# A change to a kernel

A Trainium2 kernel in Tile. Each change is traced through the code before it is run; then its result is given, and at the end why.

## The inputs

From the reference program:

~~~python
D_MODEL = 1024
BATCH = 1
SEQ = 2048
DEPTH = 1
GRID_W = 64
CTX_LEN = 256
D_MIX = D_MODEL
D_ATTN = D_MIX // 2
D_POOL = D_MIX - D_ATTN
MLA_HEADS = 4
QK_NOPE_DIM = 128
QK_ROPE_DIM = 64
QK_HEAD_DIM = QK_NOPE_DIM + QK_ROPE_DIM
V_HEAD_DIM = D_ATTN // MLA_HEADS
Q_LORA_RANK = 256
KV_LORA_RANK = 128
ROPE_AXIS_DIM = QK_ROPE_DIM // 2
ROPE_BASE = 10000.0
POOL_WINDOWS = (2, 4, 8, 16)
POOL_GROUPS = len(POOL_WINDOWS)
POOL_GROUP_DIM = D_POOL // POOL_GROUPS
Q_BLOCK = 128
NORM_EPS = 1e-6
OFF_CQ = 0
OFF_CKV = OFF_CQ + Q_LORA_RANK
OFF_KR = OFF_CKV + KV_LORA_RANK
OFF_GA = OFF_KR + QK_ROPE_DIM
OFF_PIN = OFF_GA + D_ATTN
OFF_GP = OFF_PIN + D_POOL
D_IN_PROJ = OFF_GP + D_POOL
kernel_name = "hymba_mla_pool_adaln_prefix"
_drawn_inputs = setup_inputs
def setup_inputs(seed: int = 0) -> dict:
    key = jax.random.key(seed)
    ks = jax.random.split(key, 20)
    f32 = jnp.float32
    nrm = lambda k, shape, s: jax.random.normal(k, shape, f32) * s
    return {
        "x": nrm(ks[0], (BATCH, SEQ, D_MODEL), 1.0),
        "c": nrm(ks[1], (BATCH, D_MODEL), 1.0),
        "ctx": nrm(ks[2], (BATCH, CTX_LEN, D_MODEL), 1.0),
        "c_ctx": nrm(ks[3], (D_MODEL,), 1.0),
        "w_mod": nrm(ks[4], (DEPTH, D_MODEL, 3 * D_MODEL), 0.5 * D_MODEL ** -0.5),
        "b_mod": nrm(ks[5], (DEPTH, 3 * D_MODEL), 0.02),
        "norm_g": 1.0 + nrm(ks[6], (DEPTH, D_MODEL), 0.1),
        "w_in": nrm(ks[7], (DEPTH, D_MODEL, D_IN_PROJ), D_MODEL ** -0.5),
        "q_lora_g": 1.0 + nrm(ks[8], (DEPTH, Q_LORA_RANK), 0.1),
        "w_uq": nrm(ks[9], (DEPTH, Q_LORA_RANK, MLA_HEADS * QK_HEAD_DIM), Q_LORA_RANK ** -0.5),
        "kv_lora_g": 1.0 + nrm(ks[10], (DEPTH, KV_LORA_RANK), 0.1),
        "w_ukv": nrm(ks[11], (DEPTH, KV_LORA_RANK, MLA_HEADS * (QK_NOPE_DIM + V_HEAD_DIM)), KV_LORA_RANK ** -0.5),
        "q_norm_g": 1.0 + nrm(ks[12], (DEPTH, QK_HEAD_DIM), 0.1),
        "k_norm_g": 1.0 + nrm(ks[13], (DEPTH, QK_HEAD_DIM), 0.1),
        "w_pool": nrm(ks[14], (DEPTH, POOL_GROUPS, POOL_GROUP_DIM, POOL_GROUP_DIM), POOL_GROUP_DIM ** -0.5),
        "pool_scale": 1.0 + nrm(ks[15], (DEPTH, D_POOL), 0.1),
        "w_out": nrm(ks[16], (DEPTH, D_MIX, D_MODEL), D_MIX ** -0.5),
    }
def setup_inputs(seed=0):
    import zlib
    import numpy as np
    out = dict(_drawn_inputs(seed))
    spreads = {}
    factors = {'ctx': 8.0,
     'c_ctx': 8.0,
     'b_mod': 5.518,
     'norm_g': 2.944,
     'q_lora_g': 8.0,
     'w_uq': 4.885,
     'kv_lora_g': 8.0,
     'q_norm_g': 8.0,
     'k_norm_g': 8.0,
     'pool_scale': 4.402}
    for name, (base, spread) in spreads.items():
        noise = np.random.default_rng([zlib.crc32(name.encode()), seed]).standard_normal(out[name].shape)
        drawn = base * np.exp(spread * noise) if base else spread * noise
        out[name] = __import__('jax').numpy.asarray(drawn.astype(out[name].dtype))
    for name, factor in factors.items():
        out[name] = (out[name] * factor).astype(out[name].dtype)
    return out
~~~

## The kernel

This version passes the check below.

~~~python
from contextlib import ExitStack
import concourse.bass as bass
import concourse.tile as tile
from concourse import mybir
from concourse.masks import make_identity
from concourse._compat import with_exitstack
F32 = mybir.dt.float32
F32R = mybir.dt.float32r
AF = mybir.ActivationFunctionType
ALU = mybir.AluOpType
AX = mybir.AxisListType
S, L, D = 2048, 256, 1024
KT = D // 128
H = 4
DN, DR, DV = 128, 64, 128
DQK = DN + DR
QR = 256
NTOK = 448
HB = 256
NKEY = L + S
NJ = NKEY // 128
EPS = 1e-6
SCALE = DQK ** -0.5
KW, VW = 768, 1152
CHUNKS = ((0, 512), (512, 512), (1024, 512), (1536, 512), (2048, 256))
G_A, G_PIN, G_P = 448, 960, 1472
@with_exitstack
def tile_hybrid_block(ctx: ExitStack, tc: tile.TileContext, x, c, cx, c_ctx, w_mod, b_mod, norm_g,
                      w_in, q_lora_g, w_uq, kv_lora_g, w_ukv, q_norm_g, k_norm_g, w_pool,
                      pool_scale, w_out, rope_t, edge_t, out):
    nc = tc.nc
    x, cx, out = x[0], cx[0], out[0]
    w_mod, w_in, w_uq, w_ukv, w_pool, w_out = (w[0] for w in (w_mod, w_in, w_uq, w_ukv, w_pool, w_out))
    b_mod, norm_g, q_lora_g, kv_lora_g = b_mod[0], norm_g[0], q_lora_g[0], kv_lora_g[0]
    q_norm_g, k_norm_g, pool_scale, c = q_norm_g[0], k_norm_g[0], pool_scale[0], c[0]
    cst = ctx.enter_context(tc.tile_pool(name="cst", bufs=1))
    sb = ctx.enter_context(tc.tile_pool(name="sb", bufs=1))
    sm = ctx.enter_context(tc.tile_pool(name="sm", bufs=3))
    ps = ctx.enter_context(tc.tile_pool(name="ps", bufs=1, space=bass.MemoryType.PSUM))
    dr = ctx.enter_context(tc.tile_pool(name="dr", bufs=1, space=bass.MemoryType.DRAM))
    BUFS = {"W": 5, "B": 8, "M": 6, "T": 10, "U": 5}
    PBUFS = {"A": 5, "X": 2, "O": 1}
    uid = [0]
    def nm(s):
        uid[0] += 1
        return f"{s}{uid[0]}"
    def st(tag, shape, dt=F32):
        return sb.tile([128] + list(shape), dt, tag=tag, bufs=BUFS[tag], name=nm(tag))
    def pt(tag, cols=512):
        return ps.tile([128, cols], F32, tag=tag, bufs=PBUFS[tag], name=nm("p" + tag))
    def small(n, tag):
        return sm.tile([128, n], F32, tag=tag, name=nm(tag))
    def split(src, hi, lo):
        nc.scalar.activation(out=hi, in_=src, func=AF.Copy)
        nc.vector.tensor_tensor(out=lo, in0=src, in1=hi.bitcast(F32), op=ALU.subtract)
    def rsqrt_mean(ssq, n, k, tag):
        t = small(k, tag + "m")
        nc.vector.tensor_scalar(out=t, in0=ssq, scalar1=1.0 / n, scalar2=EPS, op0=ALU.mult, op1=ALU.add)
        r = small(k, tag + "r")
        nc.gpsimd.tensor_tensor(out=r, in0=t, in1=nhalf[:, :k], op=ALU.pow)
        return r
    kd = dr.tile([H, 3, 128, 3, KW], F32, name="kd")
    vd = dr.tile([H, 2, 128, 2, VW], F32, name="vd")
    qd = dr.tile([H, 128, S], F32, name="qd")
    qrd = dr.tile([2, 128, S], F32, name="qrd")
    gad = dr.tile([H, 128, S], F32, name="gad")
    brd = dr.tile([2, H, 128, S], F32, name="brd")
    gated = dr.tile([D], F32, name="gated")
    rvd = dr.tile([16, 512], F32, name="rvd")
    ident = cst.tile([128, 128], F32, name="ident")
    make_identity(nc, ident)
    nhalf = cst.tile([128, 8], F32, name="nhalf")
    nc.vector.memset(nhalf, -0.5)
    junk = cst.tile([128, D], mybir.dt.bfloat16, name="junk")
    ones = cst.tile([128, 1], F32, name="ones")
    nc.vector.memset(ones, 1.0)
    def to_cols(vecs, name):
        rows = st("T", [128])
        n = 0
        for v in vecs:
            k = v.shape[0] // 128
            nc.sync.dma_start(out=rows[n:n + k, :], in_=v.rearrange("(a b) -> a b", b=128))
            n += k
        p = pt("X")
        nc.tensor.transpose(p[:, :n], rows[0:n, :], ident[0:n, 0:n])
        col = cst.tile([128, n], F32, name=name)
        nc.vector.tensor_copy(out=col, in_=p[:, :n])
        return col
    ccol = to_cols((c, c_ctx), "ccol")
    sc = cst.tile([128, 16], F32, name="sc")
    nc.scalar.activation(out=sc, in_=ccol, func=AF.Silu)
    half_src = {"c": (cx, 0)}
    for i in range(8):
        half_src[i] = (x, i * HB)
    xt = {}
    def load_x(hf):
        src, t0 = half_src[hf]
        t = st("B", [2, D])
        xt[hf] = t
        for k in range(2):
            nc.sync.dma_start(out=t[:, k], in_=src[t0 + k * 128:t0 + (k + 1) * 128, :])
            ssq = small(1, "xs")
            nc.scalar.activation(out=junk, in_=t[:, k], func=AF.Square, accum_out=ssq)
            r = rsqrt_mean(ssq, D, 1, "x")
            nc.vector.tensor_scalar(out=t[:, k], in0=t[:, k], scalar1=r, scalar2=None, op0=ALU.mult)
    scv = sc.rearrange("p (s k) -> p k s", k=KT)
    mcols = []
    for part in (1, 0):
        mp = [pt("A") for _ in range(2)]
        for k2 in range(KT // 2):
            wr = st("B", [2, D])
            nc.sync.dma_start(out=wr, in_=w_mod[k2 * 256:(k2 + 1) * 256, part * D:(part + 1) * D].rearrange("(k p) n -> p k n", p=128))
            for kk in range(2):
                k = 2 * k2 + kk
                for n in range(2):
                    nc.tensor.matmul(mp[n][0:2, :], lhsT=scv[:, k, :], rhs=wr[:, kk, n * 512:(n + 1) * 512],
                                     start=(k == 0), stop=(k == KT - 1))
        if part:
            load_x(0)
        mrow = st("M", [D])
        nc.scalar.copy(out=mrow[0:2, 0:512], in_=mp[0][0:2, :])
        nc.vector.tensor_copy(out=mrow[0:2, 512:1024], in_=mp[1][0:2, :])
        mc = pt("X")
        mcv = mc[:, 0:16].rearrange("p (k s) -> p k s", s=2)
        for k in range(KT):
            nc.tensor.transpose(mcv[:, k, :], mrow[0:2, k * 128:(k + 1) * 128], ident[0:2, 0:2])
        if part:
            col = to_cols((norm_g, b_mod, q_lora_g, kv_lora_g, q_norm_g[0:128], k_norm_g[0:128], pool_scale), "col")
            normc, bmc = col[:, 0:8], col[:, 8:32]
            qlc, kvlc, psc = col[:, 32:34], col[:, 34:35], col[:, 37:41]
        modc = cst.tile([128, KT, 2], F32, name=f"modc{part}")
        nc.vector.tensor_tensor(out=modc, in0=mcv, in1=bmc[:, part * 8:part * 8 + 8].unsqueeze(2).broadcast_to([128, KT, 2]),
                                op=ALU.add)
        mcols.append(modc)
    ac, shc = cst.tile([128, KT, 2], F32, name="ac"), mcols[1]
    nc.vector.scalar_tensor_tensor(out=ac, in0=mcols[0], scalar=1.0, in1=normc.unsqueeze(2).broadcast_to([128, KT, 2]),
                                   op0=ALU.add, op1=ALU.mult)
    FORDER = [(f, g) for g in range(H) for f in (G_PIN, G_P, G_A)]
    wq = []
    def load_w(n):
        f, g = FORDER[n % 12]
        raw = st("M", [KT, 128])
        nc.sync.dma_start(out=raw, in_=w_in[:, f + g * 128:f + (g + 1) * 128].rearrange("(k p) n -> p k n", p=128))
        w = st("B", [2, KT, 128], F32R)
        split(raw, w[:, 0], w[:, 1])
        wq.append(w)
    load_w(0)
    load_x(1)
    wth = [st("B", [2304], F32R) for _ in range(2)]
    wtl = st("W", [4608], F32R)
    wtok = [[w[:, 0:1792].rearrange("p (k n) -> p k n", k=4) for w in wth],
            [wtl[:, i * 1792:(i + 1) * 1792].rearrange("p (k n) -> p k n", k=4) for i in range(2)]]
    ukv = [[w[:, 1792:2304] for w in wth], [wtl[:, 3584 + i * 512:4096 + i * 512] for i in range(2)]]
    for kk in range(4):
        raw = st("M", [2, NTOK])
        nc.sync.dma_start(out=raw, in_=w_in[kk * 256:(kk + 1) * 256, 0:NTOK].rearrange("(k p) n -> p k n", p=128))
        k0 = kk % 2 * 2
        split(raw, wtok[0][kk // 2][:, k0:k0 + 2, :], wtok[1][kk // 2][:, k0:k0 + 2, :])
    uw_ = st("W", [4608], F32R)
    uq = [uw_[:, i * 1536:(i + 1) * 1536].rearrange("p (k n) -> p k n", k=2) for i in range(2)]
    wp_ = st("M", [2, H, 128], F32R)
    wph, wpl = wp_[:, 0], wp_[:, 1]
    raw = st("M", [H, 128])
    nc.sync.dma_start(out=raw, in_=w_pool.rearrange("g c d -> c g d"))
    split(raw, wph, wpl)
    raw = st("M", [H * 256])
    nc.sync.dma_start(out=raw, in_=w_ukv)
    nc.vector.tensor_scalar(out=raw, in0=raw, scalar1=kvlc, scalar2=None, op0=ALU.mult)
    for i in range(2):
        split(raw[:, i * 512:(i + 1) * 512], ukv[0][i], ukv[1][i])
    for k in range(2):
        raw = st("M", [H * DQK])
        nc.sync.dma_start(out=raw, in_=w_uq[k * 128:(k + 1) * 128, :])
        nc.vector.tensor_scalar(out=raw, in0=raw, scalar1=qlc[:, k:k + 1], scalar2=None, op0=ALU.mult)
        split(raw, uq[0][:, k, :], uq[1][:, k, :])
    gqk = cst.tile([128, 1], F32, name="gqk")
    nc.vector.tensor_tensor(out=gqk, in0=col[:, 35:36], in1=col[:, 36:37], op=ALU.mult)
    edge = cst.tile([128, 4, 16], F32, name="edge")
    nc.sync.dma_start(out=edge, in_=edge_t.partition_broadcast(128))
    gr = cst.tile([128, 2, 2, DR], F32, name="gr")
    for i, g in ((0, q_norm_g), (1, k_norm_g)):
        nc.sync.dma_start(out=gr[:, i, 0], in_=g[DN:].partition_broadcast(128))
        a, b = (gr[:, i, j].rearrange("p (a b c) -> p a b c", a=2, b=2) for j in range(2))
        for j in range(2):
            nc.vector.tensor_copy(out=b[:, :, j], in_=a[:, :, 1 - j])
    kg = gr[:, 1, 0]
    hT = {}
    def prod(hf):
        if hf not in xt:
            load_x(hf)
        t = xt.pop(hf)
        si = 1 if hf == "c" else 0
        hw = st("W", [2, KT, HB], F32R)
        hi, lo = hw[:, 0], hw[:, 1]
        hT[hf] = (hi, lo)
        for k2 in range(KT // 2):
            p = pt("X")
            pv = p.rearrange("p (k n) -> p k n", k=2)
            for kk in range(2):
                for k in range(2):
                    kt = k2 * 2 + kk
                    nc.tensor.transpose(pv[:, kk, k * 128:(k + 1) * 128], t[:, k, kt * 128:(kt + 1) * 128], ident)
            h = st("T", [2, HB])
            for kk in range(2):
                kt = k2 * 2 + kk
                nc.vector.tensor_scalar(out=h[:, kk, :], in0=pv[:, kk, :], scalar1=ac[:, kt, si:si + 1],
                                        scalar2=shc[:, kt, si:si + 1], op0=ALU.mult, op1=ALU.add)
            split(h, hi[:, k2 * 2:k2 * 2 + 2, :], lo[:, k2 * 2:k2 * 2 + 2, :])
            yield
    def tok(hf, k):
        hi, lo = hT[hf]
        is_c = hf == "c"
        c0 = QR if is_c else 0
        if not is_c:
            cs = st("U", [2, DR])
            nc.sync.dma_start(out=cs, in_=rope_t[hf * 2 + k])
            tab = st("U", [4, DR])
            nc.gpsimd.tensor_tensor(out=tab.rearrange("p (a b) d -> p a b d", a=2), in0=gr,
                                    in1=cs.unsqueeze(1).broadcast_to([128, 2, 2, DR]), op=ALU.mult)
        if True:
            j = k if is_c else 2 + hf * 2 + k
            t0 = 0 if is_c else hf * HB + k * 128
            ksl = slice(k * 128, (k + 1) * 128)
            p = pt("A")
            n = 0
            for kt in range(KT):
                wh, wl = (w[kt // 4][:, kt % 4, c0:NTOK] for w in wtok)
                for a, b in ((hi, wh), (hi, wl), (lo, wh)):
                    nc.tensor.matmul(p[:, c0:NTOK], lhsT=a[:, kt, ksl], rhs=b, start=(n == 0), stop=(n == 23))
                    n += 1
            u = st("T", [NTOK])
            nc.scalar.copy(out=u[:, c0:NTOK], in_=p[:, c0:NTOK])
            ssq = small(3, "us")
            for i, (a, b) in enumerate(((0, 256), (256, 384), (384, 448))):
                if i or not is_c:
                    nc.scalar.activation(out=junk[:, a:b], in_=u[:, a:b], func=AF.Square, accum_out=ssq[:, i:i + 1])
            rkv = rsqrt_mean(ssq[:, 1:2], 128, 1, "kv")
            nc.vector.tensor_scalar(out=u[:, 256:384], in0=u[:, 256:384], scalar1=rkv, scalar2=None, op0=ALU.mult)
            kr = sm.tile([128, DR], F32, tag="krp", bufs=2, name=nm("kr"))
            if is_c:
                nc.gpsimd.tensor_tensor(out=kr, in0=u[:, 384:448], in1=kg, op=ALU.mult)
            else:
                rq = rsqrt_mean(ssq[:, 0:1], QR, 1, "cq")
                nc.vector.tensor_scalar(out=u[:, 0:256], in0=u[:, 0:256], scalar1=rq, scalar2=None, op0=ALU.mult)
                kr2 = sm.tile([128, DR], F32, tag="krq", bufs=2, name=nm("kr2"))
                nc.gpsimd.tensor_tensor(out=kr, in0=u[:, 384:448], in1=tab[:, 2, :], op=ALU.mult)
                uv = u[:, 384:448].rearrange("p (a b c) -> p a b c", a=2, b=2)
                sv = tab[:, 3, :].rearrange("p (a b c) -> p a b c", a=2, b=2)
                kv2 = kr2.rearrange("p (a b c) -> p a b c", a=2, b=2)
                for b in range(2):
                    nc.gpsimd.tensor_tensor(out=kv2[:, :, b, :], in0=uv[:, :, 1 - b, :], in1=sv[:, :, b, :], op=ALU.mult)
                nc.gpsimd.tensor_tensor(out=kr, in0=kr, in1=kr2, op=ALU.add)
            yield
            first = 2 if is_c else 0
            tp = pt("X")
            for i in range(first, 3):
                nc.tensor.transpose(tp[:, i * 128:(i + 1) * 128], u[:, i * 128:(i + 1) * 128], ident)
            lh, ll = st("T", [3, 128], F32R), st("T", [3, 128], F32R)
            tv = tp[:, 0:384].rearrange("p (i n) -> p i n", i=3)
            split(tv[:, first:], lh[:, first:], ll[:, first:])
            yield
            kvp = [pt("A") for _ in range(2)]
            for b in range(2):
                for n, (a, w) in enumerate(((lh, 0), (lh, 1), (ll, 0))):
                    nc.tensor.matmul(kvp[b], lhsT=a[:, 2, :], rhs=ukv[w][b],
                                     start=(n == 0), stop=(n == 2))
            sk = small(H, "sk")
            vh, vl = st("T", [H, 128], F32R), st("T", [H, 128], F32R)
            kn = st("T", [H, 128])
            krs = st("U", [H, DR])
            for b in range(2):
                v4 = kvp[b].rearrange("p (h n) -> p h n", h=2)
                for i in range(2):
                    nc.scalar.activation(out=junk[:, 0:128], in_=v4[:, i, 0:128], func=AF.Square,
                                         accum_out=sk[:, 2 * b + i:2 * b + i + 1])
                split(v4[:, :, 128:256], vh[:, 2 * b:2 * b + 2, :], vl[:, 2 * b:2 * b + 2, :])
            nc.vector.tensor_scalar(out=sk, in0=sk, scalar1=ssq[:, 2:3], scalar2=None, op0=ALU.add)
            rk = rsqrt_mean(sk, DQK, H, "k")
            for b in range(2):
                v4 = kvp[b].rearrange("p (h n) -> p h n", h=2)
                nc.vector.tensor_tensor(out=kn[:, 2 * b:2 * b + 2, :], in0=v4[:, :, 0:128],
                                        in1=rk[:, 2 * b:2 * b + 2].unsqueeze(2).broadcast_to([128, 2, 128]),
                                        op=ALU.mult)
            nc.vector.tensor_tensor(out=krs, in0=kr.unsqueeze(1).broadcast_to([128, H, DR]),
                                    in1=rk.unsqueeze(2).broadcast_to([128, H, DR]), op=ALU.mult)
            kt_, ksl2 = j // 6, slice((j % 6) * 128, (j % 6 + 1) * 128)
            vt_, vsl = j // 9, slice((j % 9) * 128, (j % 9 + 1) * 128)
            nc.sync.dma_start(out=vd[:, vt_, :, 0, vsl].rearrange("h p n -> p h n"), in_=vh.bitcast(F32))
            nc.sync.dma_start(out=vd[:, vt_, :, 1, vsl].rearrange("h p n -> p h n"), in_=vl.bitcast(F32))
            if not is_c:
                qs = st("M", [H, DQK])
                qsf = qs.rearrange("p h n -> p (h n)")
                sqq = small(H, "sq")
                for b in range(2):
                    qp = pt("A")
                    n = 0
                    for i in range(2):
                        for a, w in ((lh, 0), (lh, 1), (ll, 0)):
                            nc.tensor.matmul(qp[:, 0:384], lhsT=a[:, i, :], rhs=uq[w][:, i, b * 384:(b + 1) * 384],
                                             start=(n == 0), stop=(n == 5))
                            n += 1
                    nc.scalar.copy(out=qsf[:, b * 384:(b + 1) * 384], in_=qp[:, 0:384])
                for h in range(H):
                    nc.scalar.activation(out=junk[:, 0:DQK], in_=qs[:, h, :], func=AF.Square, accum_out=sqq[:, h:h + 1])
                rq = rsqrt_mean(sqq, DQK, H, "q")
                nc.vector.tensor_tensor(out=qs, in0=qs, in1=rq.unsqueeze(2).broadcast_to([128, H, DQK]), op=ALU.mult)
                m1 = st("U", [H, DR])
                m2 = st("U", [H, DR])
                nc.gpsimd.tensor_tensor(out=m1, in0=qs[:, :, DN:], in1=tab[:, 0:1, :].broadcast_to([128, H, DR]),
                                        op=ALU.mult)
                for a in range(2):
                    for b in range(2):
                        o = a * 32 + b * 16
                        s = DN + a * 32 + (1 - b) * 16
                        nc.gpsimd.tensor_tensor(out=m2[:, :, o:o + 16], in0=qs[:, :, s:s + 16],
                                                in1=tab[:, 1:2, o:o + 16].broadcast_to([128, H, 16]), op=ALU.mult)
                nc.gpsimd.tensor_tensor(out=m1, in0=m1, in1=m2, op=ALU.add)
            yield
            tp = pt("X")
            for h in range(H):
                nc.tensor.transpose(tp[:, h * 128:(h + 1) * 128], kn[:, h, :], ident)
            kh, kl = st("T", [H, 128], F32R), st("T", [H, 128], F32R)
            khf, tpf = kh.rearrange("p h n -> p (h n)"), kl.rearrange("p h n -> p (h n)")
            nc.scalar.activation(out=khf, in_=tp, func=AF.Identity, scale=gqk)
            nc.vector.scalar_tensor_tensor(out=tpf, in0=tp, scalar=gqk, in1=khf.bitcast(F32),
                                           op0=ALU.mult, op1=ALU.subtract)
            nc.sync.dma_start(out=kd[:, kt_, :, 0, ksl2].rearrange("h p n -> p h n"), in_=kh.bitcast(F32))
            nc.sync.dma_start(out=kd[:, kt_, :, 1, ksl2].rearrange("h p n -> p h n"), in_=kl.bitcast(F32))
            tp = pt("X")
            for i in range(2):
                nc.tensor.transpose(tp[:, i * 128:(i + 1) * 128],
                                    krs[:, 2 * i:2 * i + 2, :].rearrange("p h n -> p (h n)"), ident)
            rh, rl = st("U", [2, 128], F32R), st("U", [2, 128], F32R)
            split(tp[:, 0:256].rearrange("p (i n) -> p i n", i=2), rh, rl)
            for b in range(2):
                for r, t in ((0, rh), (64, rl)):
                    nc.sync.dma_start(out=kd[b::2, kt_, r:r + 64, 2, ksl2].rearrange("h p n -> p h n"),
                                      in_=t[b * 64:(b + 1) * 64].bitcast(F32))
            if is_c:
                return
            tp = pt("X")
            for h in range(H):
                nc.tensor.transpose(tp[:, h * 128:(h + 1) * 128], qs[:, h, 0:DN], ident)
            qo = st("T", [H, 128])
            nc.scalar.copy(out=qo.rearrange("p h n -> p (h n)"), in_=tp)
            nc.sync.dma_start(out=qd[:, :, t0:t0 + 128].rearrange("h p n -> p h n"), in_=qo)
            tp = pt("X")
            for i in range(2):
                nc.tensor.transpose(tp[:, i * 128:(i + 1) * 128],
                                    m1[:, 2 * i:2 * i + 2, :].rearrange("p h n -> p (h n)"), ident)
            qro = st("U", [2, 128])
            nc.vector.tensor_copy(out=qro, in_=tp[:, 0:256].rearrange("p (i n) -> p i n", i=2))
            nc.sync.dma_start(out=qrd[:, :, t0:t0 + 128].rearrange("h p n -> p h n"), in_=qro)
    pinc = cst.tile([128, H, 16], F32, name="pinc")
    nc.vector.memset(pinc, 0.0)
    gpc = cst.tile([128, H, 8], F32, name="gpc")
    nc.vector.memset(gpc, 0.0)
    def feat_mm(n, halves, got):
        if n + 1 < 48:
            load_w(n + 1)
        w = wq.pop(0)
        p = pt("A")
        for i, hf in enumerate(halves):
            hi, lo = hT[hf]
            m = 0
            for kt in range(KT):
                for a, b in ((0, hi), (0, lo), (1, hi)):
                    nc.tensor.matmul(p[:, i * HB:(i + 1) * HB], lhsT=w[:, a, kt, :], rhs=b[:, kt, :],
                                     start=(m == 0), stop=(m == 23))
                    m += 1
            if i == 0:
                yield
        got.append(p)
    def feat(b):
        halves = (2 * b, 2 * b + 1)
        t0 = b * 512
        last = t0 + 512 == S
        o0 = max(t0 - 8, 0)
        o1 = S if last else t0 + 504
        a, e = o0 - t0 + 16, o1 - t0 + 16
        for g in range(H):
            got = []
            pin = st("T", [536])
            nc.gpsimd.tensor_copy(out=pin[:, 0:16], in_=pinc[:, g, :])
            yield from feat_mm(b * 12 + g * 3, halves, got)
            nc.scalar.copy(out=pin[:, 16:528], in_=got.pop())
            if last:
                nc.gpsimd.memset(pin[:, 528:536], 0.0)
            else:
                nc.gpsimd.tensor_copy(out=pinc[:, g, :], in_=pin[:, 512:528])
            rng = {g + 1: (a, e)}
            for m in range(g + 1, 1, -1):
                hh = 2 ** (m - 2)
                rng[m - 1] = (rng[m][0] - hh, rng[m][1] + hh)
            cur = pin
            for m in range(1, g + 2):
                lo_, hi_ = rng[m]
                nxt = st("T", [536])
                dl, dh = (1, 0) if m == 1 else (2 ** (m - 2), 2 ** (m - 2))
                nc.vector.tensor_tensor(out=nxt[:, lo_:hi_], in0=cur[:, lo_ - dl:hi_ - dl],
                                        in1=cur[:, lo_ + dh:hi_ + dh], op=ALU.add)
                cur = nxt
            if b == 0:
                nc.vector.tensor_tensor(out=cur[:, 16:24], in0=cur[:, 16:24], in1=edge[:, g, 0:8], op=ALU.mult)
            if last:
                nc.vector.tensor_tensor(out=cur[:, 520:528], in0=cur[:, 520:528], in1=edge[:, g, 8:16], op=ALU.mult)
            nc.vector.scalar_tensor_tensor(out=cur[:, a:e], in0=cur[:, a:e], scalar=1.0 / 2 ** (g + 1),
                                           in1=pin[:, a:e], op0=ALU.mult, op1=ALU.subtract)
            ph, pl = st("T", [536], F32R), st("T", [536], F32R)
            split(cur[:, a:e], ph[:, a:e], pl[:, a:e])
            yield
            gp = st("T", [520])
            nc.gpsimd.tensor_copy(out=gp[:, 0:8], in_=gpc[:, g, :])
            yield from feat_mm(b * 12 + g * 3 + 1, halves, got)
            nc.scalar.activation(out=gp[:, 8:520], in_=got.pop(), func=AF.Silu)
            if not last:
                nc.gpsimd.tensor_copy(out=gpc[:, g, :], in_=gp[:, 512:520])
            yield
            yield from feat_mm(b * 12 + g * 3 + 2, halves, got)
            ga = st("T", [512])
            nc.scalar.activation(out=ga, in_=got.pop(), func=AF.Silu)
            nc.sync.dma_start(out=gad[g, :, t0:t0 + 512], in_=ga)
            n0 = a
            while n0 < e:
                n1 = e if e - n0 <= 512 else n0 + 260
                pp = pt("O")
                for n, (w, r) in enumerate(((wph, ph), (wph, pl), (wpl, ph))):
                    nc.tensor.matmul(pp[:, 0:n1 - n0], lhsT=w[:, g, :], rhs=r[:, n0:n1],
                                     start=(n == 0), stop=(n == 2))
                bo = st("T", [512])
                nc.vector.scalar_tensor_tensor(out=bo[:, 0:n1 - n0], in0=pp[:, 0:n1 - n0], scalar=psc[:, g:g + 1],
                                               in1=gp[:, n0 - 8:n1 - 8], op0=ALU.mult, op1=ALU.mult)
                nc.sync.dma_start(out=brd[1, g, :, t0 + n0 - 16:t0 + n1 - 16], in_=bo[:, 0:n1 - n0])
                n0 = n1
            yield
    def gate_row():
        acc = st("M", [D])
        for k in range(KT):
            yield
            wr = st("M", [D])
            nc.sync.dma_start(out=wr, in_=w_mod[k * 128:(k + 1) * 128, 2 * D:3 * D])
            if k == 0:
                nc.vector.tensor_scalar(out=acc, in0=wr, scalar1=sc[:, 0:1], scalar2=None, op0=ALU.mult)
            else:
                nc.vector.scalar_tensor_tensor(out=acc, in0=wr, scalar=sc[:, k:k + 1], in1=acc,
                                               op0=ALU.mult, op1=ALU.add)
        yield
        g = st("M", [D])
        bm = st("M", [D])
        nc.sync.dma_start(out=bm[0:1, :], in_=b_mod[2 * D:3 * D].unsqueeze(0))
        for n in range(2):
            p = pt("X")
            nc.tensor.matmul(p[0:1, :], lhsT=ones, rhs=acc[:, n * 512:(n + 1) * 512], start=True, stop=True)
            nc.vector.tensor_tensor(out=g[0:1, n * 512:(n + 1) * 512], in0=p[0:1, :],
                                    in1=bm[0:1, n * 512:(n + 1) * 512], op=ALU.add)
        nc.sync.dma_start(out=gated.unsqueeze(0), in_=g[0:1, :])
    def run(*gens):
        for g in gens:
            for _ in g:
                pass
    def side(items):
        for it in items:
            if callable(it):
                it()
                yield
            else:
                yield from it()
    AT = (0, 1, 3, 5)
    KV_AT, ATT_AT, ATT_N = 76, 88, 3
    TOK_AT = dict(zip([(hf, k) for hf in (0, 1, "c", 2, 3, 4, 5, 6, 7) for k in range(2)],
                      (0, 4, 8, 12, 16, 20, 25, 30, 35, 40, 49, 54, 59, 64, 72, 75, 78, 81)))
    PROD_AT = {"c": (4, 2), 2: (20, 1), 4: (40, 2), 6: (64, 2)}
    GATE_AT = (30, 2)
    plan = {}
    for key, s0 in TOK_AT.items():
        g = tok(*key)
        for d in AT:
            plan.setdefault(s0 + d, []).insert(0, g)
    for hf, (s0, d) in PROD_AT.items():
        g = prod(hf)
        for i in range(4):
            plan.setdefault(s0 + d * i, []).append(g)
    g = gate_row()
    for i in range(10):
        plan.setdefault(GATE_AT[0] + GATE_AT[1] * i, []).append(g)
    K, V, qop = {}, {}, {}
    def load_k(h, tiles):
        for i in tiles:
            t = st("B", [3, KW], F32R)
            nc.sync.dma_start(out=t.bitcast(F32), in_=kd[h, i])
            K.setdefault(h, []).append(t)
    def load_v(h, tiles=(0, 1)):
        for i in tiles:
            t = st("B", [2, VW], F32R)
            nc.sync.dma_start(out=t.bitcast(F32), in_=vd[h, i])
            V.setdefault(h, []).append(t)
    qraw = {}
    def load_q(blk):
        h, qb = blk
        qn, qr = st("T", [512]), st("T", [512])
        rsl = slice(qb * 32, (qb + 1) * 32)
        nc.sync.dma_start(out=qn.rearrange("p (n r) -> p n r", n=16),
                          in_=qd[h].rearrange("p (n r) -> p n r", n=16)[:, :, rsl])
        r0 = (h % 2) * 64
        for i in range(2):
            nc.sync.dma_start(out=qr[i * 64:(i + 1) * 64, :].rearrange("p (n r) -> p n r", n=16),
                              in_=qrd[h // 2, r0:r0 + 64].rearrange("p (n r) -> p n r", n=16)[:, :, rsl])
        qraw[blk] = (qn, qr)
    def split_q(blk):
        h, qb = blk
        qn, qr = qraw.pop(blk)
        t = qslot[(h * 4 + qb) % 2]
        for a, raw in ((0, qn), (2, qr)):
            v = raw.rearrange("p (s n i r) -> p s i n r", s=2, n=4, i=2)
            tv = t.rearrange("p a (s i n r) -> p a s i n r", s=2, n=4, i=2)
            for s in range(2):
                split(v[:, s], tv[:, a, s], tv[:, a + 1, s])
        qop[blk] = t
    qslot, tbuf, pbuf = [], [], []
    blocks = [(h, qb) for h in range(H) for qb in range(4)]
    TP, RS = {}, {}
    def ksegs(c0, w):
        segs = []
        while w:
            i, o = divmod(c0, KW)
            n = min(w, KW - o)
            segs.append((i, o, n))
            c0, w = c0 + n, w - n
        return segs
    def scores(p, i):
        blk = blocks[p // 2]
        kt, q = K[blk[0]], qop[blk]
        q0 = (p % 2) * 256 + i * 128
        qs = slice(q0, q0 + 128)
        if i == 0:
            if p < 2:
                tbuf.append(st("W", [4, 2, NJ, 32]))
            TP[p] = tbuf[p % 2]
        mx = small(8, "mx")
        sp = []
        for n, (c0, w) in enumerate(CHUNKS):
            b = pt("A" if n < 4 else "X")
            s0 = 0
            for ki, o, sn in ksegs(c0, w):
                for m, (a, c) in enumerate(((0, 0), (0, 1), (1, 0), (2, 2), (3, 2))):
                    nc.tensor.matmul(b[:, s0:s0 + sn], lhsT=q[:, a, qs], rhs=kt[ki][:, c, o:o + sn],
                                     start=(m == 0), stop=(m == 4))
                s0 += sn
            nc.vector.reduce_max(mx[:, n:n + 1], b[:, :w], axis=AX.X)
            sp.append(b)
            if n < 4:
                yield
        ng = small(1, "nm")
        nc.vector.reduce_max(ng, mx[:, 0:5], axis=AX.X)
        nc.vector.tensor_scalar(out=ng, in0=ng, scalar1=-SCALE, scalar2=None, op0=ALU.mult)
        rs = small(5, f"rs{p % 2}{i}")
        for n, (c0, w) in enumerate(CHUNKS):
            e = st("T", [512])
            nc.scalar.activation(out=e[:, :w], in_=sp[n][:, :w], func=AF.Exp, bias=ng, scale=SCALE,
                                 accum_out=rs[:, n:n + 1])
            j0, j1 = c0 // 128, (c0 + w) // 128
            nc.vector.transpose(TP[p][:, :, i, j0:j1, :].rearrange("p q j b -> p j q b"),
                                e[:, :w].rearrange("p (j q b) -> p j q b", q=4, b=32))
        RS.setdefault(p // 2, []).append(rs)
        yield
    PT = {}
    def shuffle(p):
        src = TP.pop(p)
        if p < 2:
            pbuf.append(st("W", [4, 2, NJ, 32]))
        dst = pbuf[p % 2]
        for iq in range(4):
            for jq in range(4):
                nc.sync.dma_start(out=dst[32 * jq:32 * jq + 32, iq], in_=src[32 * iq:32 * iq + 32, jq])
        PT[p] = dst
    O = {}
    def pv(p):
        blk = blocks[p // 2]
        if p % 2 == 0:
            O[p // 2] = pt("O")
        o = O[p // 2][:, (p % 2) * 256:(p % 2) * 256 + 256]
        src = PT.pop(p).rearrange("p q i j b -> p (q i) j b")
        ts = []
        def halves(j2):
            t = st("M", [2, 2, 8, 32], F32R)
            s2 = src[:, :, 2 * j2:2 * j2 + 2, :].rearrange("p x j b -> p j x b")
            nc.scalar.activation(out=t[:, 0], in_=s2, func=AF.Copy)
            eng = nc.vector if j2 == 4 else nc.gpsimd
            eng.tensor_tensor(out=t[:, 1], in0=s2, in1=t[:, 0].bitcast(F32), op=ALU.subtract)
            ts.append(t)
        for j2 in range(NJ // 2):
            if j2 == 0:
                halves(0)
                halves(1)
            if j2 + 2 < NJ // 2:
                halves(j2 + 2)
            t = ts.pop(0)
            for jj in range(2):
                j = 2 * j2 + jj
                v = V[blk[0]][j // 9]
                vsl = slice((j % 9) * 128, (j % 9 + 1) * 128)
                for m, (a, c) in enumerate(((0, 0), (1, 0), (0, 1))):
                    nc.tensor.matmul(o, lhsT=v[:, a, vsl], rhs=t[:, c, jj], start=(j == 0 and m == 0),
                                     stop=(j == NJ - 1 and m == 2))
            yield
    def norm(n):
        h, qb = blocks[n]
        s4 = small(4, "s4")
        for i in range(4):
            nc.vector.reduce_sum(s4[:, i:i + 1], RS[n][i], axis=AX.X)
        nc.vector.reciprocal(out=s4, in_=s4)
        b = pt("X")
        nc.tensor.transpose(b[0:4, 0:128], s4, ident)
        rr = sm.tile([4, 128], F32, tag="rr", bufs=2, name=nm("rr"))
        nc.vector.tensor_copy(out=rr, in_=b[0:4, 0:128])
        nc.sync.dma_start(out=rvd[n].rearrange("(s n i r) -> s i n r", s=2, n=4, i=2)[0],
                          in_=rr[0:2].rearrange("i (n r) -> i n r", n=4))
        nc.sync.dma_start(out=rvd[n].rearrange("(s n i r) -> s i n r", s=2, n=4, i=2)[1],
                          in_=rr[2:4].rearrange("i (n r) -> i n r", n=4))
        rb = st("T", [512])
        nc.sync.dma_start(out=rb, in_=rvd[n].partition_broadcast(128))
        ga = st("T", [512])
        nc.sync.dma_start(out=ga, in_=gad[h, :, qb * 512:(qb + 1) * 512])
        nc.gpsimd.tensor_tensor(out=ga.rearrange("p (r n) -> p r n", n=16),
                                in0=ga.rearrange("p (r n) -> p r n", n=16),
                                in1=rb.rearrange("p (n r) -> p r n", n=16), op=ALU.mult)
        return ga
    def finish(n, gau):
        h, qb = blocks[n]
        br = st("T", [512])
        nc.vector.tensor_tensor(out=br.rearrange("p (r n) -> p r n", n=16),
                                in0=O.pop(n).rearrange("p (n r) -> p r n", n=16),
                                in1=gau.rearrange("p (r n) -> p r n", n=16), op=ALU.mult)
        nc.sync.dma_start(out=brd[0, h, :, qb * 512:(qb + 1) * 512], in_=br)
    wo = []
    def out_weights():
        for k2 in range(4):
            raw = st("B", [2, D])
            nc.sync.dma_start(out=raw, in_=w_out[k2 * 256:(k2 + 1) * 256, :].rearrange("(k p) n -> p k n", p=128))
            w = st("W", [2, 2, D], F32R)
            split(raw, w[:, 0], w[:, 1])
            wo.append(w)
    NP = 2 * len(blocks)
    def pv_all():
        for p in range(NP):
            if p % 2:
                gau = norm(p // 2)
            yield from pv(p)
            if p % 2:
                finish(p // 2, gau)
    LAG, PER = 22, 10
    pg = pv_all()
    def attn():
        done = 0
        for p in range(NP):
            if p % 2 == 0 and p // 2 + 1 < len(blocks):
                load_q(blocks[p // 2 + 1])
            gc = p * PER
            h = p // 8 + 1
            if h < H and p % 8 in (4, 5, 6):
                load_k(h, (p % 8 - 4,))
            for i in range(2):
                for _ in scores(p, i):
                    gc += 1
                    if gc % 20 == 15 and p // 2 + 1 < len(blocks):
                        split_q(blocks[p // 2 + 1])
                    while done < (gc - LAG) * 9 / PER:
                        next(pg)
                        done += 1
                    yield
            shuffle(p)
            if h < H and p % 8 == 7:
                load_v(h)
    run(prod(0), prod(1))
    load_x("c")
    load_x(2)
    at = attn()
    step = 0
    for b in range(4):
        if b:
            run(prod(2 * b + 1))
            if b < 3:
                load_x(2 * b + 2)
        for _ in feat(b):
            for g in plan.pop(step, ()):
                next(g, None)
            if step == KV_AT:
                load_k(0, (0, 1))
                load_v(0, (0,))
            if step == ATT_AT:
                load_k(0, (2,))
                load_q(blocks[0])
                load_v(0, (1,))
                qw = st("W", [2, 4, 512], F32R)
                qslot.extend(qw[:, i] for i in range(2))
                split_q(blocks[0])
            if step >= ATT_AT:
                for _ in range(ATT_N):
                    next(at)
            step += 1
    for _ in at:
        pass
    out_weights()
    for _ in pg:
        pass
    gb = st("M", [D])
    nc.sync.dma_start(out=gb, in_=gated.partition_broadcast(128))
    for t2 in range(8):
        t0 = t2 * HB
        br = st("B", [8, HB])
        nc.sync.dma_start(out=br, in_=brd[:, :, :, t0:t0 + HB].rearrange("a h p n -> p (a h) n"))
        bh, bl = st("B", [8, HB], F32R), st("B", [8, HB], F32R)
        split(br, bh, bl)
        for k in range(2):
            xr = st("M", [D])
            nc.sync.dma_start(out=xr, in_=x[t0 + k * 128:t0 + (k + 1) * 128, :])
            ksl = slice(k * 128, (k + 1) * 128)
            for n in range(2):
                nsl = slice(n * 512, (n + 1) * 512)
                b = pt("A")
                m = 0
                for kt in range(8):
                    w = wo[kt // 2]
                    for a, c in ((bh, 0), (bh, 1), (bl, 0)):
                        nc.tensor.matmul(b, lhsT=a[:, kt, ksl], rhs=w[:, c, kt % 2, nsl], start=(m == 0), stop=(m == 23))
                        m += 1
                o = st("T", [512])
                nc.vector.tensor_tensor(out=o, in0=b, in1=gb[:, nsl], op=ALU.mult)
                nc.gpsimd.tensor_tensor(out=xr[:, nsl], in0=o, in1=xr[:, nsl], op=ALU.add)
            nc.sync.dma_start(out=out[t0 + k * 128:t0 + (k + 1) * 128, :], in_=xr)
_INS = ['x', 'c', 'ctx', 'c_ctx', 'w_mod', 'b_mod', 'norm_g', 'w_in', 'q_lora_g', 'w_uq', 'kv_lora_g',
        'w_ukv', 'q_norm_g', 'k_norm_g', 'w_pool', 'pool_scale', 'w_out']
_TABS = ('rope_t', 'edge_t')
def _shape_tables():
    import numpy as np
    row = np.repeat(np.arange(S // 64, dtype=np.float32), 64)
    colp = np.tile(np.arange(64, dtype=np.float32), S // 64)
    inv = np.float32(10000.0) ** (-np.arange(16, dtype=np.float32) / np.float32(16))
    ar, ak = row[:, None] * inv, colp[:, None] * inv
    ang = np.concatenate([ar, ar, ak, ak], axis=-1).astype(np.float32)
    cos, sin = np.cos(ang).astype(np.float32), np.sin(ang).astype(np.float32)
    sin[:, 0:16] *= -1
    sin[:, 32:48] *= -1
    rope = np.stack([cos, sin], axis=1).reshape(16, 128, 2, DR)
    edge = np.ones((4, 16), np.float32)
    t = np.concatenate([np.arange(8), np.arange(S - 8, S)])
    for g in range(4):
        w = 2 ** (g + 1)
        cnt = np.clip(t - w // 2 + w, 0, S) - np.clip(t - w // 2, 0, S)
        edge[g] = (np.float32(w) / cnt.astype(np.float32)).astype(np.float32)
    return [np.ascontiguousarray(a) for a in (rope, edge.reshape(64))]
def kernel(**inputs):
    import numpy as _np
    import concourse.bacc as _bacc
    import concourse.tile as _tile
    from concourse import mybir as _mybir
    from concourse.bass_utils import run_bass_kernel_spmd as _run
    nc = _bacc.Bacc("TRN2", target_bir_lowering=False, num_devices=1, dynamic_dma_scratch_size=1024)
    arrays, args = {}, []
    vals = [(n, _np.ascontiguousarray(inputs[n])) for n in _INS]
    vals += list(zip(_TABS, _shape_tables()))
    for name, a in vals:
        arrays[f"in_{name}_dram"] = a
        args.append(nc.dram_tensor(f"in_{name}_dram", a.shape, _mybir.dt.from_np(a.dtype), kind="ExternalInput").ap())
    args.append(nc.dram_tensor("out_0_dram", (1, S, D), F32, kind="ExternalOutput").ap())
    with _tile.TileContext(nc, schedule_with_timeline_sim=True) as tc:
        tile_hybrid_block(tc, *args)
    r = _run(nc, [arrays], core_ids=[0])
    return r.results[0]["out_0_dram"]
~~~

## The check

Each version is built for the chip and then run in the instruction-level simulator with its race detector on. The run must end, and the outputs must be finite and agree with the reference within bounds. A version can fail by a data race, a semaphore race, a deadlock, NaN or inf, wrong values, a read of memory that it has not written, or a refusal by the build. The simulator fills memory that was never written with NaN and refuses most reads of bytes that still belong to an earlier tile. Tile gives a tile its slot at its first write; tiles of one tag take their slots in the order in which the code first writes them, while other ready work may be reordered; a deadlock over slots is found when the kernel is built.

## Change 1, to the kernel above

~~~diff
--- before.py
+++ after.py
@@ -466,10 +466,10 @@
             else:
                 yield from it()
     AT = (0, 1, 3, 5)
-    KV_AT, ATT_AT, ATT_N = 76, 88, 3
+    KV_AT, Q_AT, ATT_AT, ATT_N = 76, 83, 86, 3
     TOK_AT = dict(zip([(hf, k) for hf in (0, 1, "c", 2, 3, 4, 5, 6, 7) for k in range(2)],
-                      (0, 4, 8, 12, 16, 20, 25, 30, 35, 40, 49, 54, 59, 64, 72, 75, 78, 81)))
-    PROD_AT = {"c": (4, 2), 2: (20, 1), 4: (40, 2), 6: (64, 2)}
+                      (0, 4, 8, 12, 16, 20, 25, 30, 35, 40, 48, 52, 56, 60, 66, 70, 73, 76)))
+    PROD_AT = {"c": (4, 2), 2: (20, 1), 4: (40, 2), 6: (60, 2)}
     GATE_AT = (30, 2)
     plan = {}
     for key, s0 in TOK_AT.items():
@@ -687,7 +687,7 @@
             if step == KV_AT:
                 load_k(0, (0, 1))
                 load_v(0, (0,))
-            if step == ATT_AT:
+            if step == Q_AT:
                 load_k(0, (2,))
                 load_q(blocks[0])
                 load_v(0, (1,))
~~~

### Trace

1. Hunks, in order.
- Constants: `Q_AT` = 83 is new; `ATT_AT` goes from 88 to 86.
- `TOK_AT`: (4,0) to (7,1) move to 48, 52, 56, 60, 66, 70, 73, 76.
- `PROD_AT[6]`: (64,2) becomes (60,2). This touches tag W (`hw`) and `hT[6]`.
- The block with `load_k(0, (2,))`, `load_q`, `load_v` and `qw` moves to step 83 (tags B, T, W). Attention starts at 86 (tags A, X, T, W, O, M, and later B).

2. Step numbers. Each `g` of `feat` yields six times: three inside `feat_mm`, three outside. That is 24 per `b`, so b=3 is steps 72 to 95 and its g=3 is 90 to 95. For g=3, the third `feat_mm` gets its `p` after step 93's plan work and before step 94's.

3. Do the moved loads read DRAM already written? `AT = (0, 1, 3, 5)` puts the last stage of (7,1) at 81. K tile 2 (j 12 to 17) is loaded at 83. At 76 K tiles 0 and 1 need j < 12, so hf ≤ 4, written by 57. V tile 1 needs `vd` writes from step 79. These close.

4. Is `hT[6]` whole when tok(6,0) reads it? `prod(6)` runs at 60, 62, 64, 66, one `k2` each; kt 6 and 7 are written at 66. `plan.setdefault(s0 + d, []).insert(0, g)` puts tok first, and `plan.setdefault(s0 + d * i, []).append(g)` puts prod last. At 66 tok(6,0) runs its whole `for kt in range(KT)` with `lhsT=a[:, kt, ksl]` before k2=3 writes. Previously the last write was at 70 and the read at 72. So kt 6 and 7 are read before this tile's write: a fault in the simulated run, if the build finishes.

5. Tag W, five slots, during attention. `wtl` and `uw_` have their last reads at 79 (third stage of tok(7,1)), so they are free. `hT[6]`, `hT[7]`, `qw` (83), `tbuf[0]` and `pbuf[0]` fill five. `tbuf[1]` is the sixth, and waits until `hT[6]` or `hT[7]` ends, which needs matmuls of the third g=3 `feat_mm`.

6. When does `tbuf[1]` get its first write? `scores` yields five times, and its transposes come just before the fifth. With three calls per step from 86, calls 13 to 15 fall at step 90, so `scores(1,0)` asks for `tbuf[1]` there. Calls 16 to 18 are at 91, 19 to 21 at 92, 22 to 24 at 93. Its five `e` tiles stay held in tag T until the transposes run.

7. Tag T, ten slots. `qn`, `qr` of `load_q(blocks[1])` are freed by `split_q` at gc = 15. Then g=3's `pin`, the `nxt` chain, `ph`, `pl` and `gp` pass: at most five stuck `e` plus a few, within ten as the chain drains. Left held are five `e`, `ph`, `pl`, `gp` (until the `pp` work before step 95): eight. `scores(1,1)` at call 20 asks for five more `e`; two fit. Its third Exp waits for an old `e`, hence for `tbuf[1]`.

8. Tag A, five banks. `scores(1,1)` chunks 0 and 1 drain into the two `e` tiles; chunks 2 and 3 keep two banks. Calls 21 to 24 ask for four A tiles for `scores(2,0)`: three fit, the fourth waits. Only then, before step 94, does the third `feat_mm` ask for `p = pt("A")`, behind that fourth tile in tag order.

9. Can any release break this? The fourth A needs a bank from `scores(1,1)` chunk 2 or 3, or from `scores(2,0)`. The first needs a T slot; the second has its Exps after chunk 4 and its `e` tiles behind the stuck ones in T. `ph`, `pl`, `gp` end only at `pp`, later in code, whose `pp` is itself behind `O[0]`: `(gc - LAG) * 9 / PER` first exceeds 0 at gc = 23, now step 93. T waits for W, W for `hT[6]`/`hT[7]`, they for `p`, `p` for A, A for T: a cycle. Reordering other ready work does not alter the tag order.

10. Does the count agree with the passing version? From 88, call 15 is at 92 and calls 16 to 18 at 93. The third `feat_mm` then follows three A tiles of `scores(1,1)`, making four of five, so `hT` is released. gc = 23 comes at 95, after the last `pp`. The old start fits; the new one does not.

11. Ranking. The slot cycle is met while the kernel is built. The early read of `hT[6]` kt 6 and 7 (step 4) is certain in program order but would be met only in a simulated run. The expected first failure is a deadlock over slots, with the stale read next.

Verdict before the run: it deadlocks (chance of passing: 2 in 100).

### Result

The version deadlocked.

~~~text
DeadlockException: Deadlock detected!
Tile W1217_6616 (needed by I-6696, InstStreamTranspose from kernel.py::562) is waiting for a slot of tag 'W' of pool 'sb' (bufs=5); all of that tag's slots are held by W1001_5396, W1165_6266, W1181_6382, W1216_6599, W855_4620.
Tile T1255_6840 (needed by I-6841, InstActivation from kernel.py::559) is waiting for a slot of tag 'T' of pool 'sb' (bufs=10); all of that tag's slots are held by T1230_6694, T1231_6697, T1232_6700, T1233_6703, T1234_6706, T1239_6753, T1240_6754, T1245_6784, T1253_6834, T1254_6837.
Tile B1426_7893 (needed by I-7894, InstDMACopy from kernel.py::490) is waiting for a slot of tag 'B' of pool 'sb' (bufs=8); all of that tag's slots are held by B1093_5868, B1094_5870, B1095_5872, B1161_6257, B1164_6264, B1247_6788, B1345_7421, B1383_7644.
Tile pA1269_6939 (needed by I-6940, InstMatmult from kernel.py::546) is waiting for a slot of tag 'A' of pool 'ps' (bufs=5); all of that tag's slots are held by pA1244_6777, pA1249_6816, pA1262_6872, pA1263_6904, pA1264_6916.
Tile pO1287_7080 (needed by I-7081, InstMatmult from kernel.py::428) is waiting for a slot of tag 'O' of pool 'ps' (bufs=1); all of that tag's slots are held by pO1265_6923.
Tile pX1295_7126 (needed by I-7127, InstMatmult from kernel.py::546) is waiting for a slot of tag 'X' of pool 'ps' (bufs=2); all of that tag's slots are held by pX1250_6823, pX1272_6980.
If the tiles on a line above must be live at the same time, raise bufs= for their tag or give some of them another tag.
  line 766, in kernel: with _tile.TileContext(nc, schedule_with_timeline_sim=True) as tc:
~~~

## Trying a fix

Steps 6 to 9 found the cycle: W1217_6616 is `tbuf[1]`, T1255_6840 a stuck `e`, pA1269_6939 the fourth `scores(2,0)` bank. Step 4 adds `hT[6]`'s early read. Repair: at most 22 calls by step 94 (bank for `p`, last `pp` before `O[0]`), and `prod(6)` complete before 66.

~~~diff
--- before.py
+++ after.py
@@ -470,5 +470,5 @@
     TOK_AT = dict(zip([(hf, k) for hf in (0, 1, "c", 2, 3, 4, 5, 6, 7) for k in range(2)],
                       (0, 4, 8, 12, 16, 20, 25, 30, 35, 40, 48, 52, 56, 60, 66, 70, 73, 76)))
-    PROD_AT = {"c": (4, 2), 2: (20, 1), 4: (40, 2), 6: (60, 2)}
+    PROD_AT = {"c": (4, 2), 2: (20, 1), 4: (40, 2), 6: (60, 1)}
     GATE_AT = (30, 2)
     plan = {}
@@ -696,5 +696,5 @@
                 split_q(blocks[0])
             if step >= ATT_AT:
-                for _ in range(ATT_N):
+                for _ in range(ATT_N - (90 <= step < 95)):
                     next(at)
             step += 1
~~~

Attention still starts at 86, but makes 20 calls by step 93: two A banks are stuck, so the third `feat_mm` gets one and frees `hT[6]` for `tbuf[1]`. Call 23 falls at step 95, after the last `pp`. `prod(6)` now ends at 63, before the read at 66. `LAG` is untouched, so `pbuf` reuse keeps its order. The denser `prod(6)` and tag T, near its ten slots, are the remaining risks; both seem small. Chance of passing: 88 in 100.

The patched version passed the check.

The run confirms that the patched version builds and passes; it was not run on a chip. The call limit cures the slot cycle and gives up five of the fifteen attention calls of steps 90 to 94, while attention still starts at 86. By the end of step 95 attention has made 25 calls, against 24 in the kernel before the change and 30 in change 1, so little of the earlier start is left there. The need for the `PROD_AT` line rests on reading the code, since no run tested it alone. Starting tok(6,0) at step 67 or later would mend that read too.

## Why change 1 failed

The rule, from the check: a tile takes its slot at its first write, in code order within a tag. So a tile must not queue, in its tag, behind a waiting tile that can get its slot only through work that itself waits for the first tile. Before the change, `ATT_AT` = 88 kept this order.

The second rule is program order: a read sees only writes placed before it. `PROD_AT[6]` = (64, 2) once ended at 70, ahead of tok(6,0) at 72.

On a chip. The build stops while the instructions are being ordered, so no program exists and nothing reaches a chip.

The trace in hindsight. The forecast of a deadlock was right, and steps 5 to 9 decided it. The message bears out the W, T and A parts of the chain. Its O line is the `pp` behind `O[0]`: counted from the diff's line numbers, line 428 is the `pp` matmul, and the holder pO1265 is numbered between pA1264 and pA1269, the third and fourth banks of `scores(2,0)`, which is where call 23 makes `O[0]`.

The second fault, in step 4, was never met by a run: the build stopped first, and the patched version no longer has it, since `prod(6)` writes at 60, 61, 62 and 63, before tok(6,0) reads at 66.

To carry over. When an interleaved generator is started earlier, count its first writes per tag against tiles whose release still needs later instructions of the other stream, following the chain through every tag. When a producer and its consumer are both moved, compare the producer's last step with the consumer's first, including their order within one step.
